# A change to a kernel

A Trainium2 kernel in Tile for eight cores. Each change is traced through the code before it is run; then its result is given, and at the end why.

## The inputs

From the reference program:

~~~python
D_MODEL = 1024
BATCH = 1
SEQ = 512
DEPTH = 1
GRID_W = 64
NA_HEADS = 8
NA_HEAD_DIM = 64
NA_WIN_H_MAX = 8
NA_WIN_W = 16
NA_WIDTH = NA_HEADS * NA_HEAD_DIM
MLA_HEADS = 8
MLA_Q_RANK = 384
MLA_KV_RANK = 256
MLA_NOPE_DIM = 64
MLA_ROPE_DIM = 32
MLA_V_DIM = 64
MLA_WIDTH = MLA_HEADS * MLA_V_DIM
ROPE_BASE = 10000.0
Q_BLOCK = 128
MIX_WIDTH = NA_WIDTH + MLA_WIDTH
IN_PROJ_WIDTH = 3 * NA_WIDTH + MLA_Q_RANK + MLA_KV_RANK + MLA_ROPE_DIM
PEER_HEADS = 8
PEER_N_KEYS = 128
PEER_N_EXPERTS = PEER_N_KEYS * PEER_N_KEYS
PEER_KEY_DIM = 256
PEER_TOPK = 16
PEER_CHUNK = 128
PLE_DIM = 256
DN_ALPHA = float((2 * DEPTH) ** 0.25)
DN_BETA = float((8 * DEPTH) ** -0.25)
LN_EPS = 1e-5
kernel_name = "hybrid_na_mla_peer_deepnorm_block"
_drawn_inputs = setup_float32
def setup_float32(seed: int = 0) -> dict:
    key = jax.random.key(0)
    ks = jax.random.split(key, 24)
    f32 = jnp.float32
    nrm = lambda k, shape, sc: jax.random.normal(k, shape, f32) * sc
    D = D_MODEL
    qd = MLA_NOPE_DIM + MLA_ROPE_DIM
    return {
        "x": nrm(ks[0], (BATCH, SEQ, D), 1.0),
        "p": nrm(ks[1], (DEPTH, BATCH, SEQ, PLE_DIM), 1.0),
        "emb_ln_g": 1.0 + nrm(ks[2], (D,), 0.02),
        "emb_ln_b": nrm(ks[3], (D,), 0.02),
        "w_in": nrm(ks[4], (DEPTH, D, IN_PROJ_WIDTH), D ** -0.5),
        "mla_q_norm_g": 1.0 + nrm(ks[5], (DEPTH, MLA_Q_RANK), 0.02),
        "mla_kv_norm_g": 1.0 + nrm(ks[6], (DEPTH, MLA_KV_RANK), 0.02),
        "w_uq": nrm(ks[7], (DEPTH, MLA_Q_RANK, MLA_HEADS * qd), MLA_Q_RANK ** -0.5),
        "w_ukv": nrm(ks[8], (DEPTH, MLA_KV_RANK, MLA_HEADS * (MLA_NOPE_DIM + MLA_V_DIM)), MLA_KV_RANK ** -0.5),
        "na_rpb": nrm(ks[9], (DEPTH, NA_HEADS, 2 * NA_WIN_H_MAX - 1, 2 * NA_WIN_W - 1), 0.5),
        "w_o": nrm(ks[10], (DEPTH, MIX_WIDTH, D), MIX_WIDTH ** -0.5 * DN_BETA),
        "ln1_g": 1.0 + nrm(ks[11], (DEPTH, D), 0.02),
        "ln1_b": nrm(ks[12], (DEPTH, D), 0.02),
        "peer_w_q": nrm(ks[13], (DEPTH, D, PEER_HEADS * PEER_KEY_DIM), D ** -0.5),
        "peer_sub_keys": nrm(ks[14], (DEPTH, 2, PEER_N_KEYS, PEER_KEY_DIM // 2), (PEER_KEY_DIM // 2) ** -0.5),
        "peer_u": nrm(ks[15], (DEPTH, PEER_N_EXPERTS, D), D ** -0.5),
        "peer_v": nrm(ks[16], (DEPTH, PEER_N_EXPERTS, D), DN_BETA * PEER_HEADS ** -0.5),
        "ple_w": nrm(ks[17], (DEPTH, PLE_DIM, D), PLE_DIM ** -0.5 * DN_BETA),
        "ple_gate_w": nrm(ks[18], (DEPTH, D, D), D ** -0.5),
        "ple_gate_b": nrm(ks[19], (DEPTH, D), 0.02),
        "ln2_g": 1.0 + nrm(ks[20], (DEPTH, D), 0.02),
        "ln2_b": nrm(ks[21], (DEPTH, D), 0.02),
    }
def setup_float32(seed=0):
    import zlib
    import numpy as np
    out = dict(_drawn_inputs(seed))
    spreads = {}
    factors = {'mla_q_norm_g': 8.0,
     'mla_kv_norm_g': 8.0,
     'ple_gate_b': 28.182,
     'ln2_g': 8.746,
     'ln2_b': 8.128,
     'na_rpb': 4.672}
    for name, (base, spread) in spreads.items():
        noise = np.random.default_rng([zlib.crc32(name.encode()), seed]).standard_normal(out[name].shape)
        drawn = base * np.exp(spread * noise) if base else spread * noise
        out[name] = __import__('jax').numpy.asarray(drawn.astype(out[name].dtype))
    for name, factor in factors.items():
        out[name] = (out[name] * factor).astype(out[name].dtype)
    return out
def setup_inputs():
    return {k: jnp.asarray(v).astype(jnp.bfloat16) for k, v in setup_float32(0).items()}
~~~

## The kernel

This version passes the check below. Parts that the changes do not touch are left out, as marked.

~~~python
import ml_dtypes
import numpy as np
import concourse.bass as bass
import concourse.tile as tile
from concourse import mybir
from concourse.kernels.custom_comms.mesh import tile_mesh_allgather_device, tile_mesh_alltoall_device
BF = mybir.dt.bfloat16
HF = mybir.dt.float16
F32 = mybir.dt.float32
I32 = mybir.dt.int32
AF = mybir.ActivationFunctionType
ALU = mybir.AluOpType
AX = mybir.AxisListType
GROUPS = [list(range(8))]
ALL = ("core_a", "core_b", "hbm")
ALPHA = float(2 ** 0.25)
EPS = 1e-5
NEG = -1.0e30
AG = "R P F -> S P R F"
def input_shard_spec():
    return {
        "x": (None, ALL, None),
        "p": (None, None, ALL, None),
        "na_rpb": (None, ALL, None, None),
        "w_uq": (None, None, ALL),
        "w_ukv": (None, None, ALL),
        "peer_u": (None, ALL, None),
        "peer_v": (None, ALL, None),
    }
def _rope_tables():
    t = np.arange(512)
    row = (t // 64).astype(np.float32)
    col = (t % 64).astype(np.float32)
    inv = (10000.0 ** (-np.arange(0, 16, 2, dtype=np.float32) / 16)).astype(np.float32)
    ang = np.concatenate([row[:, None] * inv[None], col[:, None] * inv[None]], axis=-1)
    return np.cos(ang).astype(np.float32), np.sin(ang).astype(np.float32)
def _consts():
    cos, sin = _rope_tables()
# ... lines 39 to 41 left out
    scale = 96.0 ** -0.5
# ... lines 43 to 45 left out
    for j in range(31):
        z[j, 78 - j] = 1.0
    q = np.arange(64)
    start = np.clip(q - 8, 0, 48)
    k = np.arange(64)
    ok = (k[None] >= start[:, None]) & (k[None] < start[:, None] + 16)
    mask = np.where(ok, 0.0, NEG).astype(np.float32)
    code = []
    for i in range(16):
        n = 16 if i == 0 else 8 if i == 1 else 5 if i < 4 else 3 if i < 8 else 1
        code += [i * 16 + j for j in range(n)]
    return dict(
        ident=np.eye(128, dtype=np.float32).astype(ml_dtypes.bfloat16),
        cs=np.ascontiguousarray(cs.astype(np.float32)),
        krt=np.ascontiguousarray(krt.astype(np.float32)),
        z=z.astype(ml_dtypes.bfloat16),
        mask=mask,
        code=np.broadcast_to(np.array(code, np.float32), (128, 54)).copy(),
    )
def kernel(tc, ins, outs):
    nc = tc.nc
    C = {k: nc.inline_tensor(v, name="cst_" + k) for k, v in _consts().items()}
    V, S, T, P, D = nc.vector, nc.scalar, nc.tensor, nc.gpsimd, nc.sync
    PS = bass.MemoryType.PSUM
    def allgather(out, in_):
        tile_mesh_allgather_device(tc, out, in_, AG, replica_groups=GROUPS)
    def alltoall(out, in_):
        tile_mesh_alltoall_device(tc, out, in_, replica_groups=GROUPS)
    PE, DVE, ACT, SP = (mybir.EngineType.PE, mybir.EngineType.DVE, mybir.EngineType.Activation, mybir.EngineType.SP)
    with tc.manual_schedule(engines={PE, DVE, ACT, SP}):
        _body(tc, nc, ins, outs, C, V, S, T, P, D, PS, allgather, alltoall)
def _body(tc, nc, ins, outs, C, V, S, T, P, D, PS, allgather, alltoall):
    pers = tc.alloc_tile_pool(name="pers", bufs=1)
    rA = tc.alloc_tile_pool(name="rA", bufs=1)
    rB = tc.alloc_tile_pool(name="rB", bufs=1)
    rU = tc.alloc_tile_pool(name="rU", bufs=1)
    rC = tc.alloc_tile_pool(name="rC", bufs=1)
    ps = tc.alloc_tile_pool(name="ps", bufs=2, space=PS)
    xo = pers.tile([64, 1024], BF, name="xo")
    D.dma_start(out=xo[:], in_=ins["x"][0, :, :])
    ident = pers.tile([128, 128], BF, name="ident")
    S.dma_start(out=ident[:], in_=C["ident"][:])
    rpb = pers.tile([15, 31], BF, name="rpb")
    S.dma_start(out=rpb[:], in_=ins["na_rpb"][0, 0, :, :])
    zt = rC.tile([31, 128], BF, name="zt")
    S.dma_start(out=zt[:], in_=C["z"][:])
    prow = pers.tile([16, 128], BF, name="prow")
    prow2 = pers.tile([21, 128], BF, name="prow2")
    def load_rows(eng, dst, key, r0, n):
        src = ins[key]
        src = src[:] if len(src.shape) == 1 else src[0, :]
        eng.dma_start(out=dst[r0:r0 + n, :], in_=src.rearrange("(k p) -> k p", p=128))
    load_rows(S, prow, "emb_ln_g", 0, 8)
    load_rows(S, prow, "emb_ln_b", 8, 8)
    mhalf = pers.tile([64, 1], F32, name="mhalf")
    V.memset(mhalf[:], -0.5)
    warm = pers.tile([64, 1], F32, name="warm")
    S.activation(warm[:], mhalf[:], AF.Square)
    wB = rC.tile([128, 8, 672], BF, name="wB")
    for g in range(2):
        D.dma_start(out=wB[:, 4 * g:4 * g + 4, :],
                    in_=ins["w_in"][0, 512 * g:512 * g + 512, 1536:2208].rearrange("(k p) c -> p k c", p=128))
    mask = rC.tile([64, 64], F32, name="mask")
    D.dma_start(out=mask[:], in_=C["mask"][:])
    pid = nc.sync.partition_id()
    wA = rC.tile([128, 8, 192], BF, name="wA")
    for j in range(3):
        D.dma_start(out=wA[:, :, 64 * j:64 * j + 64],
                    in_=ins["w_in"][0].rearrange("(k p) c -> p k c", p=128)[:, :, bass.ds(pid * 64 + 512 * j, 64)])
    krt = pers.tile([64, 64], F32, name="krt")
    D.dma_start(out=krt[:], in_=C["krt"][bass.ds(pid * 64, 64), :])
    for key, r0, n in (("ln1_g", 0, 8), ("ln1_b", 8, 8), ("mla_q_norm_g", 16, 3), ("mla_kv_norm_g", 19, 2)):
        load_rows(D, prow2, key, r0, n)
    ones = pers.tile([1, 64], BF, name="ones")
    P.memset(ones[:], 1.0)
    kmask = pers.tile([128, 2], I32, name="kmask")
    P.memset(kmask[:, 0:1], -128)
    P.memset(kmask[:, 1:2], -256)
    kidx = pers.tile([128, 128], I32, name="kidx")
    P.iota(kidx[:], pattern=[[1, 128]], base=0, channel_multiplier=0)
    io16 = pers.tile([128, 16, 64], BF, name="io16")
    P.iota(io16[:], pattern=[[1, 16], [0, 64]], base=0, channel_multiplier=0, allow_small_or_imprecise_dtypes=True)
    io2 = pers.tile([128, 128, 2], BF, name="io2")
    P.iota(io2[:], pattern=[[1, 128], [0, 2]], base=0, channel_multiplier=0, allow_small_or_imprecise_dtypes=True)
    identh = pers.tile([128, 128], HF, name="identh")
    V.tensor_copy(identh[:], ident[:])
    def ln_stats(src, st, i):
        V.bn_stats(out=st[:, i, :], in_=src[:, 512 * i:512 * i + 512])
    def ln_apply(src, st, nm, dt):
        mv = pers.tile([64, 2], F32, name=nm + "mv")
        V.bn_aggr(out=mv[:], in_=st[:])
        rs = pers.tile([64, 1], F32, name=nm + "rs")
        V.tensor_scalar(out=rs[:], in0=mv[:, 1:2], scalar1=EPS, scalar2=None, op0=ALU.add)
        P.tensor_tensor(out=rs[:], in0=rs[:], in1=mhalf[:], op=ALU.pow)
        y = pers.tile([64, 1024], dt, name=nm + "y", tag="ly" if nm != "l1" else "l1y")
        V.tensor_scalar(out=y[:], in0=src[:], scalar1=mv[:, 0:1], scalar2=rs[:, 0:1], op0=ALU.subtract, op1=ALU.mult)
        return y
    def affine_rows(y, g, b, nm):
        o = pers.tile([64, 1024], F32, name=nm)
        P.tensor_tensor(out=o[:], in0=y[:], in1=g[:], op=ALU.mult)
        P.tensor_tensor(out=o[:], in0=o[:], in1=b[:], op=ALU.add)
        return o
    def transpose_rows(y, gcol, bcol, nm, dt):
        o = pers.tile([128, 8, 64], dt, name=nm)
        for h, (k0, k1) in enumerate(((0, 5), (5, 8))):
            pt = ps.tile([128, k1 - k0, 64], dt, name="tp")
            for k in range(k0, k1):
                T.transpose(pt[:, k - k0, :], y[:, 128 * k:128 * k + 128], (ident if dt == BF else identh)[0:64, 0:64])
            if h == 0:
                t1 = pers.tile([128, 5, 64], F32, name="t1")
                V.tensor_tensor(out=t1[:], in0=pt[:], in1=gT[:, gcol:gcol + 5].unsqueeze(2).to_broadcast([128, 5, 64]), op=ALU.mult)
                V.tensor_tensor(out=o[:, 0:5, :], in0=t1[:], in1=gT[:, bcol:bcol + 5].unsqueeze(2).to_broadcast([128, 5, 64]), op=ALU.add)
            else:
                for k in range(k0, k1):
                    S.activation(o[:, k, :], pt[:, k - k0, :], AF.Identity, scale=gT[:, gcol + k:gcol + k + 1],
                                 bias=gT[:, bcol + k:bcol + k + 1])
        return o
    est = pers.tile([64, 2, 6], F32, name="est")
    rps = ps.tile([31, 15], BF, name="tp")
    T.transpose(rps[:], rpb[:], ident[0:15, 0:15])
    rpbT = rC.tile([31, 15], BF, name="rpbT")
# ... lines 167 to 169 left out
    gT = pers.tile([128, 37], F32, name="gT")
    gps = ps.tile([128, 16], BF, name="tp")
# ... lines 172 to 175 left out
    hTa = rC.tile([128, 8, 8, 64], HF, name="hTa")
    allgather(hTa[:].rearrange("p r k t -> p r (k t)"), hTo[:].rearrange("p k t -> p (k t)"))
    zk = ps.tile([64, 288], F32, name="mm")
    zq = ps.tile([64, 384], F32, name="mm")
# ... lines 180 to 183 left out
    gps2 = ps.tile([128, 21], BF, name="tp")
# ... lines 185 to 187 left out
    for hb in range(2):
        tps = ps.tile([64, 32, 16], F32, name="ut")
# ... lines 190 to 192 left out
    wuqb = rC.tile([128, 3, 96], BF, name="wuqb")
    wukvb = rC.tile([128, 2, 128], BF, name="wukvb")
    wuq = rC.tile([128, 3, 128], HF, name="wuq")
    wukv = rC.tile([128, 2, 128], HF, name="wukv")
    cs = rC.tile([128, 512], F32, name="cs")
    wo = rC.tile([128, 8, 1024], BF, name="wo")
    def load_wo(hp, q):
        D.dma_start(out=wo[64 * hp:64 * hp + 64, 4 * q:4 * q + 4, :],
                    in_=ins["w_o"][0, 512 * hp + 256 * q:512 * hp + 256 * q + 256, :].rearrange("(r p) d -> p r d", p=64))
    V.memset(wuqb[0:1, 0, 0:1], 0.0)
    D.dma_start(out=wuqb[:], in_=ins["w_uq"][0].rearrange("(k p) c -> p k c", p=128))
    D.dma_start(out=wukvb[:], in_=ins["w_ukv"][0].rearrange("(k p) c -> p k c", p=128))
    D.dma_start(out=cs[:], in_=C["cs"][:])
    load_wo(0, 0)
    load_wo(0, 1)
    crow = rC.tile([64, 768], HF, name="crow")
    P.memset(crow[:, 640:704], 0.0)
    sq = rC.tile([64, 384], F32, name="sq")
    ss = pers.tile([64, 2], F32, name="ss")
    S.activation(sq[:, 0:256], zk[:, 0:256], AF.Square, accum_out=ss[:, 1:2])
    S.activation(sq[:], zq[:], AF.Square, accum_out=ss[:, 0:1])
    rr = pers.tile([64, 2], F32, name="rr")
    krc = rC.tile([64, 32], F32, name="krc")
    krs = rC.tile([64, 32], F32, name="krs")
# ... lines 217 to 219 left out
    V.tensor_tensor(out=krc[:], in0=zk[:, 256:288], in1=krt[:, 0:32], op=ALU.mult)
    V.tensor_tensor(out=ks2[:, :, 0], in0=kr2[:, :, 1], in1=sn2[:, :, 0], op=ALU.mult)
    V.tensor_tensor(out=ks2[:, :, 1], in0=kr2[:, :, 0], in1=sn2[:, :, 1], op=ALU.mult)
    V.tensor_scalar(out=rr[:, 1:2], in0=ss[:, 1:2], scalar1=1.0 / 256, scalar2=EPS, op0=ALU.mult, op1=ALU.add)
    V.tensor_tensor(out=crow[:, 704:768].rearrange("p (a c) -> p a c", a=2), in0=krc[:].unsqueeze(1).to_broadcast([64, 2, 32]),
                    in1=krs[:].unsqueeze(1).to_broadcast([64, 2, 32]), op=ALU.add)
    V.tensor_scalar(out=rr[:, 0:1], in0=ss[:, 0:1], scalar1=1.0 / 384, scalar2=EPS, op0=ALU.mult, op1=ALU.add)
    P.tensor_tensor(out=rr[:], in0=rr[:], in1=mhalf[:].to_broadcast([64, 2]), op=ALU.pow)
    V.tensor_scalar(out=crow[:, 384:640], in0=zk[:, 0:256], scalar1=rr[:, 1:2], scalar2=None, op0=ALU.mult)
    S.mul(crow[:, 0:384], zq[:], rr[:, 0:1])
    ctp = ps.tile([128, 6, 64], HF, name="tp")
    for k in (3, 4, 5, 0, 1, 2):
        T.transpose(ctp[:, k, :], crow[:, 128 * k:128 * k + 128], identh[0:64, 0:64])
    cTo = rC.tile([128, 6, 64], HF, name="cTo")
    V.tensor_copy(cTo[:], ctp[:])
    cTa = rC.tile([128, 8, 6, 64], HF, name="cTa")
    allgather(cTa[:].rearrange("p r k t -> p r (k t)"), cTo[:].rearrange("p k t -> p (k t)"))
    V.memset(wo[64:65, 0, 0:1], 0.0)
    TB = rC.tile([128, 1024], BF, name="TB")
# ... lines 239 to 245 left out
        V.tensor_scalar(out=wuq[:, k, 0:96], in0=wuqb[:, k, :], scalar1=gT[:, 32 + k:33 + k], scalar2=None, op0=ALU.mult)
    for k in range(2):
        V.tensor_scalar(out=wukv[:, k, :], in0=wukvb[:, k, :], scalar1=gT[:, 35 + k:36 + k], scalar2=None, op0=ALU.mult)
# ... lines 249 to 254 left out
    bc = {}
    def load_bc(key):
        bc[key] = pers.tile([64, 1024], BF, name="bc_" + key, tag="bc_" + key.replace("emb_ln", "ln2"))
        src = ins[key]
        src = src[:].unsqueeze(0) if len(src.shape) == 1 else src[0:1, :]
        D.dma_start(out=bc[key][:], in_=src.to_broadcast([64, 1024]))
    load_bc("emb_ln_g")
    load_bc("emb_ln_b")
    uT = rB.tile([128, 8, 2048], BF, name="uT", offset=0)
    uview = ins["peer_u"][0].rearrange("(e p) d -> p e d", p=128)
    un = []
    def load_u(g):
        ut = rU.tile([128, 2, 1024], BF, name="un%d" % g, offset=4096 * (g % 4))
        D.dma_start(out=ut[:], in_=uview[:, 2 * g:2 * g + 2, :])
        un.append(ut)
    for g in range(2):
        load_u(g)
    skr = pers.tile([128, 2, 128], BF, name="skr")
    D.dma_start(out=skr[:], in_=ins["peer_sub_keys"][0].rearrange("a k d -> k a d"))
    po = pers.tile([64, 256], BF, name="po")
    D.dma_start(out=po[:], in_=ins["p"][0, 0, :, :])
    gb = pers.tile([1, 1024], BF, name="gb")
    D.dma_start(out=gb[:], in_=ins["ple_gate_b"][0:1, :])
    codef = pers.tile([128, 54], F32, name="codef")
    D.dma_start(out=codef[:], in_=C["code"][:])
    wq = rA.tile([128, 8, 2048], BF, name="wq", tag="big")
    def load_wq(k):
        D.dma_start(out=wq[:, k, :], in_=ins["peer_w_q"][0, 128 * k:128 * k + 128, :])
    for k in range(4):
        load_wq(k)
    qk = ps.tile([128, 512], F32, name="mm")
    for k in range(8):
        T.matmul(qk[:], lhsT=wA[:, k, 0:128], rhs=hTa[:, :, k, :], start=(k == 0), stop=(k == 7))
    QT = [rC.tile([64, 512], HF, name="QTn"), rC.tile([128, 512], HF, name="QTm")]
    KT = [rC.tile([64, 512], HF, name="KTn"), rC.tile([128, 512], HF, name="KTm")]
    vT = rC.tile([128, 512], BF, name="vT")
    Vr = rC.tile([128, 2, 4, 64], BF, name="Vr")
    S.mul(QT[0][:], qk[0:64, :], 0.125)
    V.tensor_copy(KT[0][:], qk[64:128, :])
    vn = ps.tile([64, 512], F32, name="mm")
# ... lines 295 to 297 left out
    sums = rC.tile([128, 2, 4], F32, name="sums")
    negm = rC.tile([128, 2, 4], F32, name="negm")
    arow = rC.tile([128, 4, 128], BF, name="arow")
# ... lines 301 to 303 left out
    def score(n):
        hd, i = divmod(n, 4)
        sp = ps.tile([128, 512], F32, name="sc")
        T.matmul(sp[:], lhsT=QT[hd][:, 128 * i:128 * i + 128], rhs=KT[hd][:], start=True, stop=(hd == 1))
        if hd == 0:
            T.matmul(sp[:], lhsT=ident[:], rhs=TB[:, 64 * (7 - 2 * i):64 * (7 - 2 * i) + 512], start=False, stop=True)
        V.tensor_reduce(out=negm[:, hd, i:i + 1], in_=sp[:], axis=AX.X, op=ALU.max, negate=True)
        prt[n] = rC.tile([128, 512], BF, name="pr", bufs=3)
        S.activation(prt[n][:], sp[:], AF.Exp, bias=negm[:, hd, i:i + 1], accum_out=sums[:, hd, i:i + 1])
    def trans(n):
        tp = ps.tile([128, 4, 128], BF, name="tp")
        for kt in range(4):
            T.transpose(tp[:, kt, :], prt[n][:, 128 * kt:128 * kt + 128], ident[:])
        ptt[n] = rC.tile([128, 4, 128], BF, name="PT", bufs=3)
        if n in (1, 4, 6):
            S.copy(ptt[n][:], tp[:])
        else:
            V.tensor_copy(ptt[n][:], tp[:])
    def vrows(hd):
        vp = ps.tile([128, 4, 64], BF, name="tp")
        for kt in range(4):
            T.transpose(vp[:, kt, :], vT[64 * hd:64 * hd + 64, 128 * kt:128 * kt + 128], ident[64 * hd:64 * hd + 64, 64 * hd:64 * hd + 64])
        S.copy(Vr[:, hd, :, :], vp[:])
    def pv(n):
        hd, i = divmod(n, 4)
        if i == 0:
            ov[hd] = ps.tile([128, 4, 64], F32, name="mm")
        for kt in range(4):
            T.matmul(ov[hd][:, i, :], lhsT=ptt[n][:, kt, :], rhs=Vr[:, hd, kt, :], start=(kt == 0), stop=(kt == 3))
        if i == 3:
            V.reciprocal(sums[:, hd, :], sums[:, hd, :])
            V.tensor_tensor(out=arow[:, :, 64 * hd:64 * hd + 64], in0=ov[hd][:],
                            in1=sums[:, hd, :].unsqueeze(2).to_broadcast([128, 4, 64]), op=ALU.mult)
    def mla_proj():
        qm = ps.tile([128, 512], F32, name="mm")
        for k in range(3):
            T.matmul(qm[:], lhsT=wuq[:, k, :], rhs=cTa[:, :, k, :], start=(k == 0), stop=(k == 2))
        km = ps.tile([128, 512], F32, name="ut")
        for k in range(2):
            T.matmul(km[:], lhsT=wukv[:, k, :], rhs=cTa[:, :, 3 + k, :], start=(k == 0), stop=(k == 1))
        V.tensor_copy(KT[1][64:128, :].rearrange("p (r t) -> p r t", r=8), cTa[64:128, :, 5, :])
        V.tensor_tensor(out=QT[1][:], in0=qm[:], in1=cs[:], op=ALU.mult)
        S.copy(KT[1][0:64, :], km[0:64, :])
        S.copy(vT[64:128, :], km[64:128, :])
# ... lines 348 to 361 left out
    ap = ps.tile([128, 4, 128], BF, name="tp")
    for i in range(4):
        T.transpose(ap[:, i, :], arow[:, i, :], ident[:])
    aT = rC.tile([128, 512], BF, name="aT")
    V.tensor_copy(aT[:].rearrange("p (i t) -> p i t", i=4), ap[:])
    aR = rC.tile([128, 8, 64], BF, name="aR")
    alltoall(aR[:], aT[:].rearrange("p (s t) -> p s t", s=8))
    def utrans(e, eng):
        up = ps.tile([128, 8, 128], BF, name="ut")
        for k in range(8):
            T.transpose(up[:, k, :], un[e // 2][:, e % 2, 128 * k:128 * k + 128], ident[:])
        if eng == 0:
            V.tensor_copy(uT[:, :, 128 * e:128 * e + 128], up[:])
        else:
            S.copy(uT[:, :, 128 * e:128 * e + 128], up[:])
    skp = ps.tile([128, 2, 128], BF, name="tp")
    for a in range(2):
        T.transpose(skp[:, a, :], skr[:, a, :], ident[:])
    skT = pers.tile([128, 2, 128], BF, name="skT")
    S.copy(skT[:], skp[:])
    utrans(0, 0)
    V.memset(wq[0:1, 4, 0:1], 0.0)
    for k in range(4, 8):
        load_wq(k)
    for g in range(2, 4):
        load_u(g)
    ppp = ps.tile([128, 2, 64], BF, name="tp")
    for a in range(2):
        T.transpose(ppp[:, a, :], po[:, 128 * a:128 * a + 128], ident[0:64, 0:64])
    pT = pers.tile([128, 2, 64], BF, name="pT")
    V.tensor_scalar(out=pT[:], in0=ppp[:], scalar1=0.5, scalar2=None, op0=ALU.mult)
    for e in range(1, 3):
        utrans(e, e % 2)
    h0 = affine_rows(y0, bc["emb_ln_g"], bc["emb_ln_b"], "hrow")
    r1 = pers.tile([64, 1024], F32, name="r1")
    lst = pers.tile([64, 2, 6], F32, name="lst")
    for n in range(2):
        mx = ps.tile([64, 512], F32, name="mm")
        for r in range(8):
            T.matmul(mx[:], lhsT=aR[:, r, :], rhs=wo[:, r, 512 * n:512 * n + 512], start=(r == 0), stop=(r == 7))
        V.scalar_tensor_tensor(out=r1[:, 512 * n:512 * n + 512], in0=h0[:, 512 * n:512 * n + 512], scalar=ALPHA,
                               in1=mx[:], op0=ALU.mult, op1=ALU.add)
        ln_stats(r1, lst, n)
    utrans(3, 1)
    y1 = ln_apply(r1, lst, "l1", BF)
    h1To = transpose_rows(y1, 16, 24, "h1To", BF)
    h1Ta = pers.tile([128, 8, 8, 64], BF, name="h1Ta")
    allgather(h1Ta[:].rearrange("p r k t -> p r (k t)"), h1To[:].rearrange("p k t -> p (k t)"))
    ut4 = rU.tile([128, 2, 1024], BF, name="un4", offset=0)
    V.memset(ut4[0:1, 0, 0:1], 0.0)
    D.dma_start(out=ut4[:], in_=uview[:, 8:10, :])
    un.append(ut4)
    for g in range(5, 8):
        load_u(g)
    codei = pers.tile([128, 54], I32, name="codei")
    V.tensor_copy(codei[:], codef[:])
    qT = pers.tile([128, 16, 64], BF, name="qT")
    Sm = pers.tile([128, 4, 2, 128], F32, name="Sm")
    for b in range(2):
        qp = ps.tile([128, 8, 64], F32, name="mm")
        for c in range(8):
            h = (c // 4) * 4 + 2 * b + (c % 4) // 2
            m = 2 * h + c % 2
            for k in range(8):
                T.matmul(qp[:, c, :], lhsT=wq[:, k, 128 * m:128 * m + 128], rhs=h1To[:, k, :],
                         start=(k == 0), stop=(k == 7))
        V.tensor_copy(qT[:, 8 * b:8 * b + 8, :], qp[:])
        if b == 0:
            utrans(4, 1)
    for b in range(2):
        sp = ps.tile([128, 2, 2, 128], F32, name="mm")
        for hh in range(2):
            for s in range(2):
                for a in range(2):
                    c = hh * 4 + 2 * s + a
                    T.matmul(sp[64 * hh:64 * hh + 64, s, a, :], lhsT=qT[:, 8 * b + c, :], rhs=skT[:, a, :], start=True, stop=True)
        V.scalar_tensor_tensor(out=Sm[:, 2 * b:2 * b + 2].rearrange("p s a k -> p (s a) k").bitcast(I32),
                               in0=sp[:].rearrange("p s a k -> p (s a) k").bitcast(I32), scalar=kmask[:, 0:1],
                               in1=kidx[:].unsqueeze(1).to_broadcast([128, 4, 128]), op0=ALU.bitwise_and, op1=ALU.bitwise_or)
    rC.release()
    rD = tc.alloc_tile_pool(name="rD", bufs=1)
    for key in ("ln1_g", "ln1_b", "ln2_g", "ln2_b"):
        load_bc(key)
    h1 = affine_rows(y1, bc["ln1_g"], bc["ln1_b"], "hrow")
    plw = rD.tile([128, 2, 1024], BF, name="plw")
    D.dma_start(out=plw[:], in_=ins["ple_w"][0].rearrange("(k p) c -> p k c", p=128))
    gw = rD.tile([128, 8, 1024], BF, name="gw")
    for g in range(4):
        D.dma_start(out=gw[:, 2 * g:2 * g + 2, :],
                    in_=ins["ple_gate_w"][0, 256 * g:256 * g + 256, :].rearrange("(k p) c -> p k c", p=128))
    vt = rA.tile([128, 16, 1024], BF, name="vt", tag="big")
    for g in range(8):
        D.dma_start(out=vt[:, 2 * g:2 * g + 2, :], in_=ins["peer_v"][0].rearrange("(e p) d -> p e d", p=128)[:, 2 * g:2 * g + 2, :])
    Hs = rD.tile([128, 16, 512], BF, name="Hs")
    def ustream():
        for e in range(16):
            hp = ps.tile([128, 512], F32, name=("sc", "mm")[e % 2])
            if e < 11:
                utrans(5 + e, 1)
            for k in range(8):
                T.matmul(hp[:], lhsT=uT[:, k, 128 * e:128 * e + 128], rhs=h1Ta[:, :, k, :], start=(k == 0), stop=(k == 7))
                if k == 7:
                    S.activation(Hs[:, e, :], hp[:], AF.Gelu)
                yield
    us = ustream()
    def umm(n):
        for _ in range(n):
            next(us, None)
    umm(32)
    V1 = rD.tile([128, 4, 2, 16], F32, name="V1")
    for s in range(4):
# ... lines 473 to 478 left out
    cand = rD.tile([128, 4, 54], F32, name="cand")
    off = 0
    for i0, ni, nj in ((0, 1, 16), (1, 1, 8), (2, 2, 5), (4, 4, 3), (8, 8, 1)):
        V.tensor_tensor(out=cand[:, :, off:off + ni * nj].rearrange("p s (i j) -> p s i j", j=nj),
                        in0=V1[:, :, 0, i0:i0 + ni].unsqueeze(3).to_broadcast([128, 4, ni, nj]),
                        in1=V1[:, :, 1, 0:nj].unsqueeze(2).to_broadcast([128, 4, ni, nj]), op=ALU.add)
        off += ni * nj
    V.scalar_tensor_tensor(out=cand[:].bitcast(I32), in0=cand[:].bitcast(I32), scalar=kmask[:, 1:2],
                           in1=codei[:].unsqueeze(1).to_broadcast([128, 4, 54]), op0=ALU.bitwise_and, op1=ALU.bitwise_or)
    CV = rD.tile([128, 4, 16], F32, name="CV")
    for s in range(4):
        V.max(out=CV[:, s, 0:8], in_=cand[:, s, :])
    for s in range(4):
        V.match_replace(out=cand[:, s, :], in_to_replace=CV[:, s, 0:8], in_values=cand[:, s, :], imm_value=NEG)
    for s in range(4):
        V.max(out=CV[:, s, 8:16], in_=cand[:, s, :])
    EG = rD.tile([128, 3, 64], BF, name="EG")
    ex = rD.tile([128, 4, 16], F32, name="ex")
    V.tensor_tensor(out=ex[:], in0=CV[:], in1=CV[:, :, 0:1].to_broadcast([128, 4, 16]), op=ALU.subtract)
    S.activation(ex[:], ex[:], AF.Exp)
    umm(18)
    ki = rD.tile([128, 128], I32, name="ki")
    V.tensor_scalar(out=ki[:], in0=V1[:].rearrange("p s a i -> p (s a i)").bitcast(I32), scalar1=127, scalar2=None, op0=ALU.bitwise_and)
    kb = rD.tile([128, 4, 2, 16], BF, name="kb")
    V.tensor_copy(kb[:].rearrange("p s a i -> p (s a i)"), ki[:])
    ab = rD.tile([128, 2, 64], I32, name="ab")
    cvi = CV[:].rearrange("p s k -> p (s k)").bitcast(I32)
    V.tensor_scalar(out=ab[:, 0, :], in0=cvi, scalar1=4, scalar2=15, op0=ALU.logical_shift_right, op1=ALU.bitwise_and)
    V.tensor_scalar(out=ab[:, 1, :], in0=cvi, scalar1=15, scalar2=None, op0=ALU.bitwise_and)
    abb = rD.tile([128, 2, 64], BF, name="abb")
    V.tensor_copy(abb[:], ab[:])
    es = rD.tile([128, 4], F32, name="es")
    for a in range(2):
        oh = rD.tile([128, 16, 64], BF, name="oh")
        V.tensor_tensor(out=oh[:], in0=abb[:, a, :].unsqueeze(1).to_broadcast([128, 16, 64]), in1=io16[:], op=ALU.is_equal)
        V.tensor_tensor(out=oh[:].rearrange("p i (s k) -> p s i k", s=4), in0=oh[:].rearrange("p i (s k) -> p s i k", s=4),
                        in1=kb[:, :, a, :].unsqueeze(3).to_broadcast([128, 4, 16, 16]), op=ALU.mult)
        for w in (8, 4, 2):
            V.tensor_tensor(out=oh[:, 0:w, :], in0=oh[:, 0:w, :], in1=oh[:, w:2 * w, :], op=ALU.add)
        V.tensor_tensor(out=EG[:, a, :], in0=oh[:, 0, :], in1=oh[:, 1, :], op=ALU.add)
        if a == 0:
            V.tensor_reduce(out=es[:], in_=ex[:], axis=AX.X, op=ALU.add)
            V.reciprocal(es[:], es[:])
            V.tensor_tensor(out=EG[:, 2, :].rearrange("p (s k) -> p s k", s=4), in0=ex[:],
                            in1=es[:].unsqueeze(2).to_broadcast([128, 4, 16]), op=ALU.mult)
    ep = ps.tile([64, 3, 128], BF, name="tp")
    for a in range(3):
        T.transpose(ep[:, a, :], EG[:, a, :], ident[:])
    eT = rD.tile([128, 3, 64], BF, name="eT")
    V.tensor_copy(eT[0:64, :, :], ep[:, :, 0:64])
    V.tensor_copy(eT[64:128, :, :], ep[:, :, 64:128])
    gs = rD.tile([128, 128, 64], BF, name="gs")
    for ch in range(8):
        E1 = rD.tile([128, 4, 128, 2], BF, name="E1", bufs=3)
        E2 = rD.tile([128, 4, 128, 2], BF, name="E2", bufs=3)
        def tok(a):
            return eT[:, a, 8 * ch:8 * ch + 8].rearrange("p (c t) -> p c t", t=2).unsqueeze(2).to_broadcast([128, 4, 128, 2])
        iob = io2[:].unsqueeze(1).to_broadcast([128, 4, 128, 2])
        V.tensor_tensor(out=E2[:], in0=iob, in1=tok(1), op=ALU.is_equal)
        V.tensor_tensor(out=E1[:], in0=iob, in1=tok(0), op=ALU.is_equal)
        (P if ch in (2, 5) else V).tensor_tensor(out=E2[:], in0=E2[:], in1=tok(2), op=ALU.mult)
        umm(5)
        for b in range(2):
            gp = ps.tile([128, 4, 128], F32, name="ut")
            for t in range(4):
                tt = 4 * b + t
                T.matmul(gp[:, t, :], lhsT=E2[:, tt // 2, :, tt % 2], rhs=E1[:, tt // 2, :, tt % 2], start=True, stop=True)
            S.copy(gs[:, :, 8 * ch + 4 * b:8 * ch + 4 * b + 4].rearrange("p e t -> p t e"), gp[:])
    gr = rU.tile([128, 8, 16, 64], BF, name="gr", offset=0)
    alltoall(gr[:].rearrange("p r e t -> p r (e t)"), gs[:].rearrange("p (s e) t -> p s (e t)", s=8))
    umm(200)
    for e in range(16):
        V.tensor_tensor(out=Hs[:, e, :].rearrange("p (r t) -> p r t", r=8), in0=Hs[:, e, :].rearrange("p (r t) -> p r t", r=8),
                        in1=gr[:, :, e, :], op=ALU.mult)
    r2 = rD.tile([64, 1024], HF, name="r2")
    th = rD.tile([64, 512], F32, name="th", tag="oh")
    for n in range(2):
        gp = ps.tile([64, 512], F32, name=("mm", "tp")[n])
        for k in range(8):
            T.matmul(gp[:], lhsT=h1To[:, k, :], rhs=gw[:, k, 512 * n:512 * n + 512], start=(k == 0), stop=False)
        T.matmul(gp[:], lhsT=ones[:], rhs=gb[:, 512 * n:512 * n + 512], start=False, stop=True)
        S.activation(th[:], gp[:], AF.Tanh, scale=0.5)
        pp = ps.tile([64, 512], F32, name=("mm", "tp")[n])
        for k in range(2):
            T.matmul(pp[:], lhsT=pT[:, k, :], rhs=plw[:, k, 512 * n:512 * n + 512], start=(k == 0), stop=(k == 1))
        V.scalar_tensor_tensor(out=th[:], in0=th[:], scalar=1.0, in1=pp[:], op0=ALU.add, op1=ALU.mult)
        V.scalar_tensor_tensor(out=r2[:, 512 * n:512 * n + 512], in0=h1[:, 512 * n:512 * n + 512], scalar=ALPHA,
                               in1=th[:], op0=ALU.mult, op1=ALU.add)
    TA = 48
    TB2 = 64 - TA
    def hs(e, t0, n):
        return Hs[:, e, :].rearrange("p (r t) -> p r t", r=8)[:, :, t0:t0 + n]
    def exch(nm, n, off):
        a = rB.tile([128, 8, 4, n], BF, name="ys" + nm, offset=off)
        b = rB.tile([128, 8, 4, n], BF, name="yv" + nm, offset=off + 64 * n)
        return a, b
    def send(y):
        alltoall(y[1][:].rearrange("p r d t -> p r (d t)"), y[0][:].rearrange("p r d t -> p r (d t)"))
    ya = [exch("a0", TA, 0), exch("a1", TA, 128 * TA)]
    yb = [exch("b0", TB2, 256 * TA), exch("b1", TB2, 256 * TA + 128 * TB2)]
    yp = [ps.tile([128, 8, TA], F32, name=nm) for nm in ("sc", "sc", "ut", "ut")]
    for e in range(16):
        for d in range(4):
            T.matmul(yp[d][:], lhsT=vt[:, e, 128 * d:128 * d + 128], rhs=hs(e, 0, TA), start=(e == 0), stop=(e == 15))
    for d in range(4):
        (V.tensor_copy if d % 2 == 0 else S.copy)(ya[0][0][:, :, d, :], yp[d][:])
    send(ya[0])
    for d in range(4):
        yq = ps.tile([128, 8, TA], F32, name="mm")
        for e in range(16):
            T.matmul(yq[:], lhsT=vt[:, e, 512 + 128 * d:640 + 128 * d], rhs=hs(e, 0, TA), start=(e == 0), stop=(e == 15))
        (V.tensor_copy if d % 2 == 0 else S.copy)(ya[1][0][:, :, d, :], yq[:])
    send(ya[1])
    def part_b(h):
        yq = ps.tile([128, 4, 8, TB2], F32, name="sc")
        for d in range(4):
            for e in range(16):
                T.matmul(yq[:, d, :, :], lhsT=vt[:, e, 512 * h + 128 * d:512 * h + 128 * d + 128], rhs=hs(e, TA, TB2),
                         start=(e == 0), stop=(e == 15))
            if d % 2 == 1:
                src = yq[:, d - 1:d + 1, :, :].rearrange("p d r t -> p r d t")
                (V.tensor_copy if d == 3 else S.copy)(yb[h][0][:, :, d - 1:d + 1, :], src)
        send(yb[h])
    def reduce(y, h, t0, n, tag):
        fp = ps.tile([n, 4, 128], F32, name=tag)
        T.matmul(fp[:].rearrange("p d c -> p (d c)"), lhsT=identh[0:64, t0:t0 + n], rhs=r2[:, 512 * h:512 * h + 512], start=True, stop=False)
        for d in range(4):
            for r in range(8):
                T.matmul(fp[:, d, :], lhsT=y[:, r, d, :], rhs=ident[:], start=False, stop=(r == 7 and d == 3))
        return fp
    def ln2(fps, n, nm):
        st = pers.tile([n, 2, 6], F32, name="st" + nm)
        for h in range(2):
            V.bn_stats(out=st[:, h, :], in_=fps[h][:].rearrange("p d c -> p (d c)"))
        mv = pers.tile([n, 2], F32, name="mv" + nm)
        V.bn_aggr(out=mv[:], in_=st[:])
        rs = pers.tile([n, 1], F32, name="rs" + nm)
        V.tensor_scalar(out=rs[:], in0=mv[:, 1:2], scalar1=EPS, scalar2=None, op0=ALU.add)
        P.tensor_tensor(out=rs[:], in0=rs[:], in1=mhalf[0:n, :], op=ALU.pow)
        c = rB.tile([n, 1024], F32, name="c" + nm, offset=(20480 if nm == "a" else 24576))
        y = pers.tile([n, 1024], BF, name="y" + nm, tag="ly" if nm == "a" else "l1y")
        for h in range(2):
            V.scalar_tensor_tensor(out=c[:, 512 * h:512 * h + 512], in0=fps[h][:].rearrange("p d c -> p (d c)"), scalar=mv[:, 0:1],
                                   in1=bc["ln2_g"][0:n, 512 * h:512 * h + 512], op0=ALU.subtract, op1=ALU.mult)
        V.scalar_tensor_tensor(out=y[:], in0=c[:], scalar=rs[:, 0:1], in1=bc["ln2_b"][0:n, :], op0=ALU.mult, op1=ALU.add)
        return y
    part_b(0)
    fa = [reduce(ya[h][1], h, 0, TA, "tp") for h in range(2)]
    part_b(1)
    oy = ln2(fa, TA, "a")
    fb = [reduce(yb[h][1], h, TA, TB2, "ut") for h in range(2)]
    orow = outs[0][0].rearrange("(r t) d -> t r d", r=8)
    fina = rD.tile([TA, 8, 1024], BF, name="fina", tag="gs")
    allgather(fina[:], oy[:])
    D.dma_start(out=orow[0:TA], in_=fina[:])
    oz = ln2(fb, TB2, "b")
    finb = rD.tile([TB2, 8, 1024], BF, name="finb", tag="Hs")
    allgather(finb[:], oz[:])
    D.dma_start(out=orow[TA:64], in_=finb[:])
    ps.release()
    rD.release()
    rU.release()
    rB.release()
    rA.release()
    pers.release()
~~~

## The check

Each version is built for the chip and then run in the instruction-level simulator with its race detector on. The run must end, and the outputs must be finite and agree with the reference within bounds. A version can fail by a data race, a semaphore race, a deadlock, NaN or inf, wrong values, a read of memory that it has not written, or a refusal by the build. The simulator fills memory that was never written with NaN and refuses most reads of bytes that still belong to an earlier tile. Tile gives a tile its slot at its first write; tiles of one tag take their slots in the order in which the code first writes them, while other ready work may be reordered; a deadlock over slots is found when the kernel is built.

## Change 1, to the kernel above

~~~diff
--- before.py
+++ after.py
@@ -24,6 +24,7 @@
         "na_rpb": (None, ALL, None, None),
         "w_uq": (None, None, ALL),
         "w_ukv": (None, None, ALL),
+        "peer_w_q": (None, None, ALL),
         "peer_u": (None, ALL, None),
         "peer_v": (None, ALL, None),
     }
@@ -54,7 +55,11 @@
     for i in range(16):
         n = 16 if i == 0 else 8 if i == 1 else 5 if i < 4 else 3 if i < 8 else 1
         code += [i * 16 + j for j in range(n)]
+    sel = np.zeros((8, 128, 64), np.float32)
+    for c in range(8):
+        sel[c, (c % 2) * 64 + np.arange(64), np.arange(64)] = 1.0
     return dict(
+        sel=sel.reshape(1024, 64).astype(ml_dtypes.bfloat16),
         ident=np.eye(128, dtype=np.float32).astype(ml_dtypes.bfloat16),
         cs=np.ascontiguousarray(cs.astype(np.float32)),
         krt=np.ascontiguousarray(krt.astype(np.float32)),
@@ -114,6 +119,8 @@
                     in_=ins["w_in"][0].rearrange("(k p) c -> p k c", p=128)[:, :, bass.ds(pid * 64 + 512 * j, 64)])
     krt = pers.tile([64, 64], F32, name="krt")
     D.dma_start(out=krt[:], in_=C["krt"][bass.ds(pid * 64, 64), :])
+    sel = pers.tile([128, 64], BF, name="sel")
+    D.dma_start(out=sel[:], in_=C["sel"][bass.ds(pid * 128, 128), :])
     for key, r0, n in (("ln1_g", 0, 8), ("ln1_b", 8, 8), ("mla_q_norm_g", 16, 3), ("mla_kv_norm_g", 19, 2)):
         load_rows(D, prow2, key, r0, n)
     ones = pers.tile([1, 64], BF, name="ones")
@@ -264,11 +271,9 @@
     uview = ins["peer_u"][0].rearrange("(e p) d -> p e d", p=128)
     un = []
     def load_u(g):
-        ut = rU.tile([128, 2, 1024], BF, name="un%d" % g, offset=4096 * (g % 4))
+        ut = rA.tile([128, 2, 1024], BF, name="un%d" % g, offset=4096 * g)
         D.dma_start(out=ut[:], in_=uview[:, 2 * g:2 * g + 2, :])
         un.append(ut)
-    for g in range(2):
-        load_u(g)
     skr = pers.tile([128, 2, 128], BF, name="skr")
     D.dma_start(out=skr[:], in_=ins["peer_sub_keys"][0].rearrange("a k d -> k a d"))
     po = pers.tile([64, 256], BF, name="po")
@@ -277,11 +282,10 @@
     D.dma_start(out=gb[:], in_=ins["ple_gate_b"][0:1, :])
     codef = pers.tile([128, 54], F32, name="codef")
     D.dma_start(out=codef[:], in_=C["code"][:])
-    wq = rA.tile([128, 8, 2048], BF, name="wq", tag="big")
-    def load_wq(k):
-        D.dma_start(out=wq[:, k, :], in_=ins["peer_w_q"][0, 128 * k:128 * k + 128, :])
-    for k in range(4):
-        load_wq(k)
+    wq = pers.tile([128, 8, 256], BF, name="wq")
+    D.dma_start(out=wq[:], in_=ins["peer_w_q"][0].rearrange("(k p) c -> p k c", p=128))
+    for g in range(4):
+        load_u(g)
     qk = ps.tile([128, 512], F32, name="mm")
     for k in range(8):
         T.matmul(qk[:], lhsT=wA[:, k, 0:128], rhs=hTa[:, :, k, :], start=(k == 0), stop=(k == 7))
@@ -380,10 +384,11 @@
     skT = pers.tile([128, 2, 128], BF, name="skT")
     S.copy(skT[:], skp[:])
     utrans(0, 0)
-    V.memset(wq[0:1, 4, 0:1], 0.0)
-    for k in range(4, 8):
-        load_wq(k)
-    for g in range(2, 4):
+    ut4 = rA.tile([128, 2, 1024], BF, name="un4", offset=4096 * 4)
+    V.memset(ut4[0:1, 0, 0:1], 0.0)
+    D.dma_start(out=ut4[:], in_=uview[:, 8:10, :])
+    un.append(ut4)
+    for g in range(5, 8):
         load_u(g)
     ppp = ps.tile([128, 2, 64], BF, name="tp")
     for a in range(2):
@@ -402,62 +407,53 @@
         V.scalar_tensor_tensor(out=r1[:, 512 * n:512 * n + 512], in0=h0[:, 512 * n:512 * n + 512], scalar=ALPHA,
                                in1=mx[:], op0=ALU.mult, op1=ALU.add)
         ln_stats(r1, lst, n)
-    utrans(3, 1)
+    for e in range(4, 7):
+        utrans(e, 1)
     y1 = ln_apply(r1, lst, "l1", BF)
     h1To = transpose_rows(y1, 16, 24, "h1To", BF)
     h1Ta = pers.tile([128, 8, 8, 64], BF, name="h1Ta")
     allgather(h1Ta[:].rearrange("p r k t -> p r (k t)"), h1To[:].rearrange("p k t -> p (k t)"))
-    ut4 = rU.tile([128, 2, 1024], BF, name="un4", offset=0)
-    V.memset(ut4[0:1, 0, 0:1], 0.0)
-    D.dma_start(out=ut4[:], in_=uview[:, 8:10, :])
-    un.append(ut4)
-    for g in range(5, 8):
-        load_u(g)
     codei = pers.tile([128, 54], I32, name="codei")
     V.tensor_copy(codei[:], codef[:])
-    qT = pers.tile([128, 16, 64], BF, name="qT")
+    plw = pers.tile([128, 2, 1024], BF, name="plw")
+    V.memset(plw[0:1, 0, 0:1], 0.0)
+    D.dma_start(out=plw[:], in_=ins["ple_w"][0].rearrange("(k p) c -> p k c", p=128))
+    for e in range(7, 16):
+        utrans(e, 0 if e % 5 in (0, 2, 4) else 1)
+    qT = pers.tile([128, 2, 512], BF, name="qT")
     Sm = pers.tile([128, 4, 2, 128], F32, name="Sm")
-    for b in range(2):
-        qp = ps.tile([128, 8, 64], F32, name="mm")
-        for c in range(8):
-            h = (c // 4) * 4 + 2 * b + (c % 4) // 2
-            m = 2 * h + c % 2
-            for k in range(8):
-                T.matmul(qp[:, c, :], lhsT=wq[:, k, 128 * m:128 * m + 128], rhs=h1To[:, k, :],
-                         start=(k == 0), stop=(k == 7))
-        V.tensor_copy(qT[:, 8 * b:8 * b + 8, :], qp[:])
-        if b == 0:
-            utrans(4, 1)
+    for a in range(2):
+        qp = ps.tile([128, 512], F32, name="mm")
+        for k in range(8):
+            T.matmul(qp[:], lhsT=wq[:, k, 128 * a:128 * a + 128], rhs=h1Ta[:, :, k, :], start=(k == 0), stop=(k == 7))
+        S.copy(qT[:, a, :], qp[:])
     for b in range(2):
         sp = ps.tile([128, 2, 2, 128], F32, name="mm")
-        for hh in range(2):
-            for s in range(2):
-                for a in range(2):
-                    c = hh * 4 + 2 * s + a
-                    T.matmul(sp[64 * hh:64 * hh + 64, s, a, :], lhsT=qT[:, 8 * b + c, :], rhs=skT[:, a, :], start=True, stop=True)
+        for i in range(2):
+            for a in range(2):
+                T.matmul(sp[:, i, a, :], lhsT=qT[:, a, 256 * b + 128 * i:256 * b + 128 * i + 128], rhs=skT[:, a, :], start=True, stop=True)
         V.scalar_tensor_tensor(out=Sm[:, 2 * b:2 * b + 2].rearrange("p s a k -> p (s a) k").bitcast(I32),
                                in0=sp[:].rearrange("p s a k -> p (s a) k").bitcast(I32), scalar=kmask[:, 0:1],
                                in1=kidx[:].unsqueeze(1).to_broadcast([128, 4, 128]), op0=ALU.bitwise_and, op1=ALU.bitwise_or)
     rC.release()
     rD = tc.alloc_tile_pool(name="rD", bufs=1)
-    for key in ("ln1_g", "ln1_b", "ln2_g", "ln2_b"):
-        load_bc(key)
-    h1 = affine_rows(y1, bc["ln1_g"], bc["ln1_b"], "hrow")
-    plw = rD.tile([128, 2, 1024], BF, name="plw")
-    D.dma_start(out=plw[:], in_=ins["ple_w"][0].rearrange("(k p) c -> p k c", p=128))
     gw = rD.tile([128, 8, 1024], BF, name="gw")
     for g in range(4):
         D.dma_start(out=gw[:, 2 * g:2 * g + 2, :],
                     in_=ins["ple_gate_w"][0, 256 * g:256 * g + 256, :].rearrange("(k p) c -> p k c", p=128))
-    vt = rA.tile([128, 16, 1024], BF, name="vt", tag="big")
+    for key in ("ln2_g", "ln2_b"):
+        load_bc(key)
+    vts = []
     for g in range(8):
-        D.dma_start(out=vt[:, 2 * g:2 * g + 2, :], in_=ins["peer_v"][0].rearrange("(e p) d -> p e d", p=128)[:, 2 * g:2 * g + 2, :])
+        vg = rA.tile([128, 2, 1024], BF, name="vt%d" % g, offset=4096 * g)
+        D.dma_start(out=vg[:], in_=ins["peer_v"][0].rearrange("(e p) d -> p e d", p=128)[:, 2 * g:2 * g + 2, :])
+        vts.append(vg)
+    def vw(e, d):
+        return vts[e // 2][:, e % 2, 128 * d:128 * d + 128]
     Hs = rD.tile([128, 16, 512], BF, name="Hs")
     def ustream():
         for e in range(16):
             hp = ps.tile([128, 512], F32, name=("sc", "mm")[e % 2])
-            if e < 11:
-                utrans(5 + e, 1)
             for k in range(8):
                 T.matmul(hp[:], lhsT=uT[:, k, 128 * e:128 * e + 128], rhs=h1Ta[:, :, k, :], start=(k == 0), stop=(k == 7))
                 if k == 7:
@@ -492,7 +488,7 @@
         V.match_replace(out=cand[:, s, :], in_to_replace=CV[:, s, 0:8], in_values=cand[:, s, :], imm_value=NEG)
     for s in range(4):
         V.max(out=CV[:, s, 8:16], in_=cand[:, s, :])
-    EG = rD.tile([128, 3, 64], BF, name="EG")
+    EG = rD.tile([128, 4, 2, 3, 16], BF, name="EG")
     ex = rD.tile([128, 4, 16], F32, name="ex")
     V.tensor_tensor(out=ex[:], in0=CV[:], in1=CV[:, :, 0:1].to_broadcast([128, 4, 16]), op=ALU.subtract)
     S.activation(ex[:], ex[:], AF.Exp)
@@ -515,18 +511,23 @@
                         in1=kb[:, :, a, :].unsqueeze(3).to_broadcast([128, 4, 16, 16]), op=ALU.mult)
         for w in (8, 4, 2):
             V.tensor_tensor(out=oh[:, 0:w, :], in0=oh[:, 0:w, :], in1=oh[:, w:2 * w, :], op=ALU.add)
-        V.tensor_tensor(out=EG[:, a, :], in0=oh[:, 0, :], in1=oh[:, 1, :], op=ALU.add)
+        V.tensor_tensor(out=EG[:, :, :, a, :], in0=oh[:, 0, :].rearrange("p (s k) -> p s k", s=4).unsqueeze(2).to_broadcast([128, 4, 2, 16]),
+                        in1=oh[:, 1, :].rearrange("p (s k) -> p s k", s=4).unsqueeze(2).to_broadcast([128, 4, 2, 16]), op=ALU.add)
         if a == 0:
             V.tensor_reduce(out=es[:], in_=ex[:], axis=AX.X, op=ALU.add)
             V.reciprocal(es[:], es[:])
-            V.tensor_tensor(out=EG[:, 2, :].rearrange("p (s k) -> p s k", s=4), in0=ex[:],
-                            in1=es[:].unsqueeze(2).to_broadcast([128, 4, 16]), op=ALU.mult)
-    ep = ps.tile([64, 3, 128], BF, name="tp")
+            for u in range(2):
+                V.tensor_tensor(out=EG[:, :, u, 2, :], in0=ex[:], in1=es[:].unsqueeze(2).to_broadcast([128, 4, 16]), op=ALU.mult)
+    er = rD.tile([128, 8, 48], BF, name="er")
+    alltoall(er[:], EG[:].rearrange("p s u a r -> p (s u) (a r)"))
+    erc = rD.tile([128, 3, 8, 16], BF, name="erc")
+    V.tensor_copy(erc[:], er[:].rearrange("p h (a r) -> p a h r", a=3))
+    umm(10)
+    ep = ps.tile([128, 3, 64], F32, name="tp")
     for a in range(3):
-        T.transpose(ep[:, a, :], EG[:, a, :], ident[:])
+        T.matmul(ep[:, a, :], lhsT=erc[:, a, :, :].rearrange("p h r -> p (h r)"), rhs=sel[:], start=True, stop=True)
     eT = rD.tile([128, 3, 64], BF, name="eT")
-    V.tensor_copy(eT[0:64, :, :], ep[:, :, 0:64])
-    V.tensor_copy(eT[64:128, :, :], ep[:, :, 64:128])
+    V.tensor_copy(eT[:], ep[:])
     gs = rD.tile([128, 128, 64], BF, name="gs")
     for ch in range(8):
         E1 = rD.tile([128, 4, 128, 2], BF, name="E1", bufs=3)
@@ -550,20 +551,20 @@
     for e in range(16):
         V.tensor_tensor(out=Hs[:, e, :].rearrange("p (r t) -> p r t", r=8), in0=Hs[:, e, :].rearrange("p (r t) -> p r t", r=8),
                         in1=gr[:, :, e, :], op=ALU.mult)
-    r2 = rD.tile([64, 1024], HF, name="r2")
-    th = rD.tile([64, 512], F32, name="th", tag="oh")
-    for n in range(2):
-        gp = ps.tile([64, 512], F32, name=("mm", "tp")[n])
+    gp = ps.tile([128, 8, 64], F32, name="tp")
+    pp = ps.tile([128, 8, 64], F32, name="tp")
+    for d in range(8):
         for k in range(8):
-            T.matmul(gp[:], lhsT=h1To[:, k, :], rhs=gw[:, k, 512 * n:512 * n + 512], start=(k == 0), stop=False)
-        T.matmul(gp[:], lhsT=ones[:], rhs=gb[:, 512 * n:512 * n + 512], start=False, stop=True)
-        S.activation(th[:], gp[:], AF.Tanh, scale=0.5)
-        pp = ps.tile([64, 512], F32, name=("mm", "tp")[n])
+            T.matmul(gp[:, d, :], lhsT=gw[:, k, 128 * d:128 * d + 128], rhs=h1To[:, k, :], start=(k == 0), stop=False)
+        T.matmul(gp[:, d, :], lhsT=gb[:, 128 * d:128 * d + 128], rhs=ones[:], start=False, stop=True)
+    for d in range(8):
         for k in range(2):
-            T.matmul(pp[:], lhsT=pT[:, k, :], rhs=plw[:, k, 512 * n:512 * n + 512], start=(k == 0), stop=(k == 1))
-        V.scalar_tensor_tensor(out=th[:], in0=th[:], scalar=1.0, in1=pp[:], op0=ALU.add, op1=ALU.mult)
-        V.scalar_tensor_tensor(out=r2[:, 512 * n:512 * n + 512], in0=h1[:, 512 * n:512 * n + 512], scalar=ALPHA,
-                               in1=th[:], op0=ALU.mult, op1=ALU.add)
+            T.matmul(pp[:, d, :], lhsT=plw[:, k, 128 * d:128 * d + 128], rhs=pT[:, k, :], start=(k == 0), stop=(k == 1))
+    th = rD.tile([128, 8, 64], F32, name="th", tag="oh")
+    r2 = rD.tile([128, 8, 64], F32, name="r2")
+    S.activation(th[:], gp[:], AF.Tanh, scale=0.5)
+    V.scalar_tensor_tensor(out=th[:], in0=th[:], scalar=1.0, in1=pp[:], op0=ALU.add, op1=ALU.mult)
+    V.scalar_tensor_tensor(out=r2[:], in0=h1To[:], scalar=ALPHA, in1=th[:], op0=ALU.mult, op1=ALU.add)
     TA = 48
     TB2 = 64 - TA
     def hs(e, t0, n):
@@ -579,32 +580,44 @@
     yp = [ps.tile([128, 8, TA], F32, name=nm) for nm in ("sc", "sc", "ut", "ut")]
     for e in range(16):
         for d in range(4):
-            T.matmul(yp[d][:], lhsT=vt[:, e, 128 * d:128 * d + 128], rhs=hs(e, 0, TA), start=(e == 0), stop=(e == 15))
+            T.matmul(yp[d][:], lhsT=vw(e, d), rhs=hs(e, 0, TA), start=(e == 0), stop=(e == 15))
     for d in range(4):
         (V.tensor_copy if d % 2 == 0 else S.copy)(ya[0][0][:, :, d, :], yp[d][:])
     send(ya[0])
     for d in range(4):
         yq = ps.tile([128, 8, TA], F32, name="mm")
         for e in range(16):
-            T.matmul(yq[:], lhsT=vt[:, e, 512 + 128 * d:640 + 128 * d], rhs=hs(e, 0, TA), start=(e == 0), stop=(e == 15))
+            T.matmul(yq[:], lhsT=vw(e, 4 + d), rhs=hs(e, 0, TA), start=(e == 0), stop=(e == 15))
         (V.tensor_copy if d % 2 == 0 else S.copy)(ya[1][0][:, :, d, :], yq[:])
     send(ya[1])
     def part_b(h):
         yq = ps.tile([128, 4, 8, TB2], F32, name="sc")
         for d in range(4):
             for e in range(16):
-                T.matmul(yq[:, d, :, :], lhsT=vt[:, e, 512 * h + 128 * d:512 * h + 128 * d + 128], rhs=hs(e, TA, TB2),
+                T.matmul(yq[:, d, :, :], lhsT=vw(e, 4 * h + d), rhs=hs(e, TA, TB2),
                          start=(e == 0), stop=(e == 15))
             if d % 2 == 1:
                 src = yq[:, d - 1:d + 1, :, :].rearrange("p d r t -> p r d t")
-                (V.tensor_copy if d == 3 else S.copy)(yb[h][0][:, :, d - 1:d + 1, :], src)
+                S.copy(yb[h][0][:, :, d - 1:d + 1, :], src)
         send(yb[h])
-    def reduce(y, h, t0, n, tag):
+    red = rD.tile([128, 4096], F32, name="red", tag="gw")
+    redo = [0]
+    def sums4(y, h, t0, n):
+        def part(w):
+            o = redo[0]
+            redo[0] += w * 4 * n
+            return red[:, o:o + w * 4 * n].rearrange("p (r d t) -> p r d t", r=w, d=4)
+        t4, t2, t1 = part(4), part(2), part(1)
+        V.tensor_tensor(out=t4, in0=y[:, 0:4], in1=y[:, 4:8], op=ALU.add)
+        V.tensor_tensor(out=t2, in0=t4[:, 0:2], in1=t4[:, 2:4], op=ALU.add)
+        V.tensor_tensor(out=t1, in0=t2[:, 0:1], in1=t2[:, 1:2], op=ALU.add)
+        t = rD.tile([128, 4, n], HF, name="ts%d" % n, bufs=2)
+        V.tensor_tensor(out=t[:], in0=t1[:, 0], in1=r2[:, 4 * h:4 * h + 4, t0:t0 + n], op=ALU.add)
+        return t
+    def rows(t, n, tag):
         fp = ps.tile([n, 4, 128], F32, name=tag)
-        T.matmul(fp[:].rearrange("p d c -> p (d c)"), lhsT=identh[0:64, t0:t0 + n], rhs=r2[:, 512 * h:512 * h + 512], start=True, stop=False)
         for d in range(4):
-            for r in range(8):
-                T.matmul(fp[:, d, :], lhsT=y[:, r, d, :], rhs=ident[:], start=False, stop=(r == 7 and d == 3))
+            T.matmul(fp[:, d, :], lhsT=t[:, d, :], rhs=identh[:], start=True, stop=True)
         return fp
     def ln2(fps, n, nm):
         st = pers.tile([n, 2, 6], F32, name="st" + nm)
@@ -622,12 +635,16 @@
                                    in1=bc["ln2_g"][0:n, 512 * h:512 * h + 512], op0=ALU.subtract, op1=ALU.mult)
         V.scalar_tensor_tensor(out=y[:], in0=c[:], scalar=rs[:, 0:1], in1=bc["ln2_b"][0:n, :], op0=ALU.mult, op1=ALU.add)
         return y
+    orow = outs[0][0].rearrange("(r t) d -> t r d", r=8)
+    ta0 = sums4(ya[0][1], 0, 0, TA)
     part_b(0)
-    fa = [reduce(ya[h][1], h, 0, TA, "tp") for h in range(2)]
+    ta1 = sums4(ya[1][1], 1, 0, TA)
+    fa = [rows(ta0, TA, "tp"), rows(ta1, TA, "tp")]
     part_b(1)
     oy = ln2(fa, TA, "a")
-    fb = [reduce(yb[h][1], h, TA, TB2, "ut") for h in range(2)]
-    orow = outs[0][0].rearrange("(r t) d -> t r d", r=8)
+    tb0 = sums4(yb[0][1], 0, TA, TB2)
+    tb1 = sums4(yb[1][1], 1, TA, TB2)
+    fb = [rows(tb0, TB2, "ut"), rows(tb1, TB2, "ut")]
     fina = rD.tile([TA, 8, 1024], BF, name="fina", tag="gs")
     allgather(fina[:], oy[:])
     D.dma_start(out=orow[0:TA], in_=fina[:])
~~~

### Trace

1. Hunks in order.
 - `input_shard_spec` shards `peer_w_q` on columns, 256 per core.
 - `_consts` gains `sel`, [1024, 64]; `pers` gains `sel`, loaded at row `pid * 128`.
 - `load_u` moves to `rA`, offset 4096·g. `wq` shrinks to [128, 8, 256] in `pers`. Four `load_u` calls follow.
 - `un4` to `un7` load after `utrans(0, 0)`.
 - `utrans(3, 1)` becomes `for e in range(4, 7)`, and `for e in range(7, 16)` is added. `plw` moves to `pers`.
 - `qT` becomes [128, 2, 512]; queries cover 512 tokens of one head. `sp` is rebuilt.
 - `h1` and the ln1 broadcasts go; `vt` splits into `vt0..7`. `ustream` loses its `utrans`.
 - `EG` becomes [128, 4, 2, 3, 16]; `er`, `erc` and an alltoall are added; `ep` comes from matmuls with `sel`.
 - Gate and PLE work is transposed; `r2` is [128, 8, 64] F32.
 - `reduce` becomes `sums4` and `rows`; `red` takes tag `gw`.

2. Query sharding: does core c get head c? The old column block was `m = 2 * h + c % 2`, so head h spans columns 256h to 256h+255, which is the new shard. `wq` columns `128 * a` then select half a. `rhs=h1Ta[:, :, k, :]` is 8 ranks × 64 tokens, 512 F32 outputs, one 2 KiB bank. Token 64r+t sits at column 64r+t.

3. Scores: `qT[:, a, 256 * b + 128 * i : ...]` gives slot s=2b+i, partition p, token 128s+p. b=0,i=0 is tokens 0–127; b=1,i=1 is tokens 384–511. Each `sp` is 2·2·128 F32 = 2 KiB. Every product is a single `start=True, stop=True` matmul on its own columns, so a cleared bit loses no partial sum.

4. Exchange: does destination j receive its tokens? `(s u)` index j has s=j//2, and both u copies hold all 128 partitions of slot s. Core j owns tokens 64j..64j+63, at partitions 64·(j%2) onward. The printed `sel[c, (c % 2) * 64 + np.arange(64), np.arange(64)] = 1.0` picks exactly those rows. `er` index h is the sending core, hence the head. `erc` is laid out (a, h, r), so its `(h r)` merge is contiguous and `ep` is [128, 64] per a. Both u copies of fields 0, 1 and 2 are written: the first two by the `unsqueeze(2)` broadcast, field 2 by `for u in range(2)`.

5. `rA` reuse: `un7` ends at 4096·7+4096 = 32768 bytes, the size of the old `big` tag. `vt%d` overlays `un%d`, and its DMA writes follow the last listed `utrans`, so Tile's tracked dependency orders them. In `rU` only `gr` remains, 16384 bytes.

6. Space: `pers` changes by `sel` +128, `wq` +4096, `plw` +4096, two ln1 broadcasts −4096: +4224 bytes. `rD` changes by `plw` −4096, `EG` +384, `er` and `erc` +768 each, `ts48` +768, `ts16` +256: −1152. The visible sum is about 54048 (`pers`) + 81920 (`rA`, `rB`, `rU`) + 72704 (`rD`) = 208672 bytes, against the roughly 208 KiB (212992 bytes) that the Trainium skill's SBUF page calls usable. Some allocating lines are left out, so the exact total cannot be formed; the printed lines show no overflow.

7. `uT` coverage: are all 16 column blocks of 128 written? The only printed writers are in `utrans`: `uT[:, :, 128 * e:128 * e + 128]`. Calls after the change, in order: `utrans(0, 0)` gives e=0. The untouched `for e in range(1, 3)` gives e=1, 2. It lies between the hunk ending at old line 389 and the one starting at 402; their offsets (+5 after the first, 402→407 in the second) leave no room for another edit. Next, `for e in range(4, 7)` gives 4, 5, 6. Last, `for e in range(7, 16)` gives 7 to 15. The removed `utrans(3, 1)` was the only e=3 call, and no added range contains 3.

8. Could another line fill block 3? The left-out lines before `def utrans` cannot call that function, and `uT` is otherwise named only at its allocation and in `ustream`. The left-out stretch near `V1` falls after `umm(32)`. The source is loaded (`un1` holds e=2 and e=3), but its second half is never transposed. Columns 384–511 of `uT` at all eight k stay unwritten.

9. Is block 3 read? `umm(32)` runs 32 matmuls: e=0 takes 1–8, e=1 9–16, e=2 17–24, e=3 25–32. At matmul 25, `lhsT=uT[:, 0, 384:512]` is read. `uT` is the first tile at `rB` offset 0; `ys` and `yv` are placed over it only later, so no earlier tile put valid data there. The read therefore meets never-written bytes. All eight e=3 matmuls do so, and their result would go through `AF.Gelu` into `Hs[:, 3, :]`.

10. Remaining places. `gp` and `pp` are the two `tp` slots, one bank each, after `ep` was copied out; each d-group finishes before the next starts. `red` takes `gw`'s 16384 bytes after the gate matmuls; offsets reach 2·7·4·48 + 2·7·4·16 = 3584 of 4096 elements. `th` in tag `oh` is 2048 bytes, equal to `oh`. `t` and `identh` are both HF for the matmul. The new elementwise work on `ep` and `pp` in PSUM is on VectorE, with one PSUM tensor input each; the Trainium skill's PSUM page permits one. None of these gives an earlier failure.

11. Weighing: the routing rewrite is consistent, and the space total is close but shows no refusal. The certain fault is the missing e=3 transpose, met on every schedule at the twenty-fifth `ustream` matmul, well before any output. NaN would be its consequence rather than its origin. The forecast is failure by a read of `uT` bytes that were never written.

Verdict before the run: it reads memory that it has not written, or goes out of bounds (chance of passing: 3 in 100).

### Result

The version read memory that it had not written, or went out of bounds.

~~~text
concourse.bass_interp.WorkerFailure: Worker process crashed during simulation: 1 (exit code 1), 2 (exit code 1), 3 (exit code 1), 4 (exit code 1), 5 (exit code 1), 6 (exit code 1), 7 (exit code 1), 8 (exit code 1)
Worker 1 raised RuntimeError: Attempt to read data for sbuf tensor uT_357 (id: 51) accessed memory that's uninitialized
(The other workers' errors are in this exception's `raised`, and on stderr.)
~~~

## Trying a fix

Steps 7 to 9 already found this fault. The message's `uT_357` is their `uT`, whose column block for e=3 has no writer left. A repair must supply `utrans(3, 1)`; starting the range `for e in range(4, 7)` at 3 restores it where the old call stood.

~~~diff
--- before.py
+++ after.py
@@ -408,5 +408,5 @@
                                in1=mx[:], op0=ALU.mult, op1=ALU.add)
         ln_stats(r1, lst, n)
-    for e in range(4, 7):
+    for e in range(3, 7):
         utrans(e, 1)
     y1 = ln_apply(r1, lst, "l1", BF)
~~~

The calls now cover e=0, 1 to 2, 3 to 6 and 7 to 15, so all 2048 columns of `uT` are written before `umm(32)`. `un1` is loaded by then, and one more `ut` tile follows the tag's order without adding space. The remaining risk lies in code the first run never reached: the new exchange through `er`, the `red` tile, the transposed gate and the use of the rounded `h1To` in `r2`. Their shapes and counts agree, so a pass is likely. Chance of passing: 87 in 100.

The patched version passed the check.

The pass confirms that the missing call was the fault, and its block of `uT` now receives real `peer_u` rows; the patched version was not run on a chip. The patch cures the fault, adds no ordering beyond what the restored call itself needs and gives up no part of the change. The printed calls show no second gap. The exchange, the transposed gate and `sums4` passed only together with the rest, so none of them is proven alone.

## Why change 1 failed

The rule that decides is that of the check: a plain matmul's read of memory that was never written, as of `uT` here, fails, and the simulator fills such memory with NaN. Before the change, `utrans(3, 1)` protected the block: it stood ahead of `ustream`, after the load of `un[1]`.

A chip (not run) would be harmed: by the code, `Hs[:, 3, :]` would come from whatever bytes lay there, giving wrong activations for 128 experts on each core.

The trace in hindsight. The forecast was right. Steps 7 to 9 decided it and hold: the list of `utrans` calls, then the count to the twenty-fifth matmul. Step 6 rested partly on left-out allocations and said so; both versions got past the build, which settles the doubt about space. Step 8 reasoned about left-out lines from where `utrans` is defined, and the runs agree. The patched version alters only this range, so its pass also supports steps 2 to 5 and 10 in the simulator.

To carry over. When a change moves or splits the calls that fill a buffer block by block, list every index still called and compare it with every index the consumer reads, especially at the seam between two `range` loops.
